# A change to a kernel

A Trainium2 kernel in raw Bass. Each change is traced through the code before it is run; then its result is given, and at the end why.

## The inputs

From the reference program:

~~~python
D_MODEL = 1024
BATCH = 1
SEQ = 512
DEPTH = 2
GRID_W = 64
CTX_LEN = 256
N_MIXERS = 2
N_ATTN_LAYERS = (DEPTH + N_MIXERS - 1) // N_MIXERS
N_RET_LAYERS = DEPTH // N_MIXERS
HEAD_DIM = 64
N_HEADS = D_MODEL // HEAD_DIM
N_KV_HEADS = N_HEADS // 4
GQA_GROUP = N_HEADS // N_KV_HEADS
WINDOW = 128
ATTN_BLOCK = 128
ATTN_PROJ = (N_HEADS + 2 * N_KV_HEADS) * HEAD_DIM
RET_HEADS = D_MODEL // 256
RET_QK_DIM = D_MODEL // RET_HEADS
RET_V_DIM = 2 * D_MODEL // RET_HEADS
RET_VWIDTH = 2 * D_MODEL
RET_CHUNK = 128
RET_PROJ = 2 * D_MODEL + 2 * RET_VWIDTH
D_FF = -(-8 * D_MODEL // (3 * 256)) * 256
ROPE_BASE = 10000.0
EPS = 1e-6
NEG_INF = -1e30
HY_WIDTH = D_MODEL // 4
HY_GROUPS = 4
ATT_WIDTH = D_MODEL // 2
ATT_HEADS = 4
ATT_HEAD_DIM = ATT_WIDTH // (2 * ATT_HEADS)
POOL_WINDOWS = (2, 4, 8, 16)
POOL_WIDTH = D_MODEL - HY_WIDTH - ATT_WIDTH
POOL_GROUP = POOL_WIDTH // len(POOL_WINDOWS)
IN_WIDTH = 3 * HY_WIDTH + 3 * ATT_WIDTH + POOL_WIDTH
ROPE_THETA = 500000.0
def setup_inputs(seed=0):
    out = dict(first_inputs(seed))
    for name, value in second_inputs(seed + 1).items():
        if name != "x":
            out[name + "_2"] = value
    return out
def setup_inputs(seed=0):
    import zlib
    import numpy as np
    out = dict(_drawn_inputs(seed))
    spreads = {}
    factors = {'norm1_g': 4.291,
     'norm2_g': 4.164,
     'attn_q_norm': 8.0,
     'attn_k_norm': 8.0,
     'attn_sink': 8.0,
     'ret_gn_g': 6.874,
     'hy_conv_b_2': 3.981,
     'hy_fb1_2': 5.807,
     'hy_freq1_2': 5.002,
     'hy_fb2_2': 4.341,
     'hy_freq2_2': 5.056,
     'att_lq1_2': 8.0,
     'att_lk1_2': 4.78,
     'att_lk2_2': 9.41,
     'att_subln_g_2': 3.531,
     'pool_b_2': 7.455,
     'pool_scale_2': 3.926,
     'moe_bgc_2': 5.582,
     'moe_bgf_2': 28.236,
     'ple_bg_2': 27.55,
     'att_lq2_2': 3.278}
    for name, (base, spread) in spreads.items():
        noise = np.random.default_rng([zlib.crc32(name.encode()), seed]).standard_normal(out[name].shape)
        drawn = base * np.exp(spread * noise) if base else spread * noise
        out[name] = jnp.asarray(drawn.astype(out[name].dtype))
    for name, factor in factors.items():
        out[name] = (out[name] * factor).astype(out[name].dtype)
    return out
~~~

## The kernel

This version passes the check below. Parts that the changes do not touch are left out, as marked.

~~~python
import itertools
import math
from contextlib import ExitStack
import numpy as np
import concourse.bass as bass
from concourse import mybir
from concourse.alu_op_type import AluOpType as ALU
F32 = mybir.dt.float32
F32R = mybir.dt.float32r
ACT = mybir.ActivationFunctionType
AX = mybir.AxisListType
P = 128
# ... lines 13 to 64 left out
    def then_inc(self, sem, by):
        return self
# ... lines 67 to 69 left out
        self.e, self.met, self.at = e, {}, ()
    def wait_ge(self, sem, value):
        if self.met.get(sem.name, 0) < value:
            self.met[sem.name] = value
            if self.e is not None:
                self.e.wait_ge(sem, value)
# ... lines 76 to 79 left out
    def activation(self, *a, **k):
        return NOTHING if self.e is None else self.e.activation(*a, **k)
    def tensor_copy(self, *a):
        return NOTHING if self.e is None else self.e.tensor_copy(*a)
    def tensor_tensor(self, *a):
        return NOTHING if self.e is None else self.e.tensor_tensor(*a)
# ... lines 86 to 123 left out
    def done(self, *events, by=1):
        self.n += by
        for event in events:
            self.table[event] = self.n
        return self.sem, by
    def mark(self, event):
        self.table[event] = self.n
    def at(self, event):
        return self.sem, self.value(event)
# ... lines 133 to 138 left out
        self.aps, self.n, self.place, self.back, self.before = aps, 0, {}, {}, ()
# ... lines 140 to 154 left out
def build(nc, io, out):
    ctx = ExitStack()
    with ctx:
# ... lines 158 to 173 left out
        BF = sb("BF", [P, NB])
# ... lines 175 to 190 left out
        WG = sb("WG", [P, 2, 160], F32R)
# ... lines 192 to 207 left out
        XP = [(0, 0, S), (1, S, L)]
        XO = XP[:1]
        pe_done, act_done, dve_done, pool_done = (signal("s_" + n) for n in ("pe", "act", "dve", "pool"))
        prm_in, x_in, zero_out, placed, result_out = (signal(n) for n in ("l_prm", "l_x", "l_zero", "l_sc", "l_out"))
        const_in = {n: signal("l_" + n) for n in ("c_a", "c_f", "c_m", "pt0", "pt1")}
# ... lines 213 to 230 left out
        class Weights:
            def __init__(self):
# ... lines 233 to 240 left out
                for u, (name, i) in enumerate(UNITS):
# ... lines 242 to 247 left out
                    if not self.plain[u]:
                        if name.startswith("win") and i == 13:
                            p = 3
                        elif name == "ret" and i % 16 == 7:
# ... lines 252 to 300 left out
        def lo_upto(pool, event, last=len(UNITS)):
            while W.next_low < len(UNITS):
# ... lines 303 to 311 left out
                pool.tensor_tensor(lo, W.raw_aps[W.raw[u]], hi.bitcast(F32), ALU.subtract).then_inc(*pool_done.done(("lo", u)))
# ... lines 313 to 329 left out
        def act_constants(act, name, place, at, event):
            src = io[name]
            act.dma_start(BF[:, at:at + src.shape[1]], src).then_inc(*const_in[place].done(event, by=16))
        def take_bank(pe, name, n=512):
            o = bank.take(name)[:, 0:n]
            for count in bank.empty(name):
                pe.wait_ge(*count)
            return o
        def pe_project(pe, key, kt, parts, x, ready=None):
            outs = [take_bank(pe, key + (j,), n) for j, _, n in parts]
# ... lines 340 to 355 left out
        def pe_project_pair(pe, keys, parts, ready):
            outs = [[take_bank(pe, key + (j,), n) for j, _, n in parts] for key in keys]
            assert W.b == UB
            us = []
            for i, k in itertools.product(range(len(parts)), range(8)):
                j = parts[i][0]
                for z, key in enumerate(keys):
                    if i == k == 0:
                        us.append((next_unit(pe), W.u))
                    unit, u = us[z]
                    if z == 0:
                        for count in ready(k, j):
                            pe.wait_ge(*count)
                    events = [key + (j,), *([("unit", u)] if i == len(parts) - 1 else [])] if k == 7 else []
                    three(pe, outs[z][i], [x[:, k * P:(k + 1) * P] for x in unit], h_pair(k, j), k == 0, k == 7, events)
        def pe_outputs(pe, key, kt, parts, x, ready, order=None):
            order = order or range(kt)
            outs = [[take_bank(pe, key + (m, j), n) for j, _, n in parts] for m in range(2)]
# ... lines 374 to 398 left out
        def h_ready(s):
            return lambda k, j: [act_done.at(("hi", s, k, j)), (pool_done if k % 2 else dve_done).at(("lo", s, k, j))]
        def pe_tokens(pe, key, tl, us):
            j, c = (0, tl * P) if tl < 4 else (1, (tl - 4) * P)
            o = take_bank(pe, key)
# ... lines 404 to 425 left out
        def pe_mean(pe, s, j, n):
            o = take_bank(pe, ("mean", s, j), n)
# ... lines 428 to 435 left out
        def pe_root_turned(pe, s, j, n):
            o = take_bank(pe, ("rt", s, j), n)
# ... lines 438 to 443 left out
        def pe_root_spread(pe, s, j, n):
            o, r = take_bank(pe, ("rb", s, j), n), root_column(j, n)
# ... lines 446 to 481 left out
        def dve_norm_lo(dve, s, k, j, n, B):
# ... lines 483 to 485 left out
            dve.scalar_tensor_tensor(HS[j].lo[:, k, :], h, B[:, k:k + 1], HS[j].hf[:, k, :], ALU.add, ALU.subtract).then_inc(
# ... lines 487 to 495 left out
        def pool_norm(pool, s, k, j, n):
# ... lines 497 to 500 left out
            pool.tensor_tensor(HS[j].lo[:, k, :], h, HS[j].hf[:, k, :], ALU.subtract).then_inc(
# ... lines 502 to 569 left out
        def sp_ada(sp, a, b):
            for m in range(a, b):
                if m >= 40:
                    sp.wait_ge(*pe_done.at(("ada", m - 8)))
                elif m >= 32:
                    sp.wait_ge(*pe_done.at(("q", 7, 1)))
                elif m >= 19:
                    sp.wait_ge(*pe_done.at(("ada", m - 3)))
                elif m >= 12:
# ... lines 579 to 589 left out
        def pe_ada(pe):
# ... lines 591 to 593 left out
            for m in range(16):
                if m % 8 == 0:
                    take_bank(pe, ("ada", m // 8))
# ... lines 597 to 603 left out
        def pe_ada_turn(pe, b):
            if b < 2:
                take_bank(pe, ("adaT", b))
# ... lines 607 to 627 left out
        def act_ada(act):
# ... lines 629 to 646 left out
            act_constants(act, "c_l0", "c_a", 0, "c_l0")
# ... lines 648 to 691 left out
        def dve_ada1(dve, m):
            dve.wait_ge(*const_in["c_f"].at("crow"))
# ... lines 694 to 733 left out
        ONER = WG[:, 0, 0:P]
# ... lines 735 to 749 left out
        def pe_head(pe, key, ks):
            if ks[0] == 0:
                for j, _, n in XP:
                    take_bank(pe, key + (j,), n)
            pe_project_to(pe, [bank.of(key + (j,))[:, 0:n] for j, _, n in XP], key, 8, XP, h_pair, h_ready("att"), ks)
        def pe_head_pair(pe, keys):
            outs = [[take_bank(pe, key + (j,), n) for j, _, n in XP] for key in keys]
            assert W.b == UB
            units = []
            for z, k in PAIR_ORDER:
# ... lines 760 to 763 left out
                for j, _, n in XP:
                    for count in h_ready("att")(k, j) if z == 0 else ():
# ... lines 766 to 801 left out
        def pe_head_mean(pe, key):
            i = HEADS.index(key)
            for j, _, n in XP:
                if i < 4:
                    take_bank(pe, ("hm", key, j), n)
# ... lines 807 to 840 left out
        def pool_keys(pool, m):
# ... lines 842 to 845 left out
            for r in (0, 64):
                for h in (0, 64):
                    g = 2 * m + h // 64
                    pool.wait_ge(*pool_done.now())
                    pool.tensor_tensor(KLL[r:r + 64, g, :], f[h:h + 64, :], KHF[h:h + 64, g, :], ALU.subtract).then_inc(
# ... lines 851 to 860 left out
        def pool_queries(pool, g, m):
# ... lines 862 to 864 left out
            pool.tensor_tensor(QS[64:128, m, :], f[0:64, :], QF[0:64, m, :], ALU.subtract).then_inc(*pool_done.done())
            pool.wait_ge(*pool_done.now())
            pool.tensor_tensor(QS[0:64, 2 + m, :], f[64:128, :], QF[64:128, 2 + m, :], ALU.subtract).then_inc(
                *pool_done.done(("queries", g, m)))
            pool.wait_ge(*pool_done.now())
        def dve_head(dve, key):
            i = HEADS.index(key)
            for j, _, n in XP:
# ... lines 873 to 877 left out
                elif i >= 6:
# ... lines 879 to 894 left out
        def pool_head(pool, key):
            i = HEADS.index(key)
            q1, sq = hn(i, "q1", 0), hn(i, "sq", 0)
            pool.wait_ge(*const_in["c_a"].at("c_l0"))
# ... lines 899 to 915 left out
        def pe_max(pe, g, it):
# ... lines 917 to 924 left out
            elif g:
# ... lines 926 to 954 left out
        def pe_values(pe, g, t):
# ... lines 956 to 962 left out
            elif jt == 0 and blk == 1 and g:
# ... lines 964 to 1024 left out
        def pe_ada_pair(pe, m):
            if m == 24:
                pe.wait_ge(*act_done.at(("ada", 2)))
            elif m == 32:
# ... lines 1029 to 1031 left out
            elif m == 40:
# ... lines 1033 to 1036 left out
        def pe_next_head(pe, g, m, ks):
# ... lines 1038 to 1044 left out
            pe_project_to(pe, [PS[:, 6, :], PS[:, 7, 0:L]], key, 8, XP, h_pair, h_ready("att"), ks)
# ... lines 1046 to 1051 left out
        def pe_att_out(pe, g, m):
# ... lines 1053 to 1061 left out
            elif m == 0:
                pe.wait_ge(*dve_done.at(("sv", g, 5)))
                pe.wait_ge(*act_done.at(("hrr", ("q", 2 * g + 3), 0)))
            elif m == 1:
# ... lines 1066 to 1077 left out
        def act_att(act):
            act.wait_ge(*const_in["c_a"].at("c_l0"))
# ... lines 1080 to 1313 left out
        def pool_fold(pool, g, blk):
            o, c = OP[g][0 if blk < 4 else 1], blk * P - (0 if blk < 4 else S)
            pool.wait_ge(*act_done.at(("o", g, blk)))
            pool.tensor_tensor(o.lo[:, :, c:c + P], SV[blk % 2].rearrange("p (a q) -> p a q", a=2), o.hf[:, :, c:c + P],
                               ALU.subtract).then_inc(*pool_done.done(("o", g, blk)))
# ... lines 1319 to 1324 left out
        def pe_ff(pe, s, i, parts, following):
            rms_pe(pe, s, parts)
            for c, nf in enumerate(CHUNKS):
                for f in range(nf):
                    if c == f == 0:
                        pe_project_pair(pe, [(s, "gate", 0, 0), (s, "up", 0, 0)], parts, h_ready(s))
# ... lines 1331 to 1338 left out
        def act_ff(act, s, i, parts, before, following, square):
            rms_act(act, s, parts, AB[i][1][1], before)
            act_table(act, ACT.Silu)
            for c, nf in enumerate(CHUNKS):
                for f in range(nf):
                    if s == "ff0":
                        act_zero_rows(act, sum(CHUNKS[:c]) + f)
                        if c == 0 and f == 1:
                            act.wait_ge(*const_in["c_f"].at("crow"))
# ... lines 1348 to 1413 left out
        def pool_ff(pool, s, i, parts, before):
            rms_pool(pool, s, parts, before)
            for c, nf in enumerate(CHUNKS):
                for f in range(nf):
                    for j, _, n in parts:
                        lo_upto(pool, (s, "gate", c, f, j))
                    for j, _, n in parts:
                        pool.wait_ge(*act_done.at((s, "act", c, f, j)))
                        pool.tensor_tensor(A_PAIR[j].lo[:, f, :], act_ring.of((s, c, f, j))[:, 0:n], A_PAIR[j].hf[:, f, :],
                                           ALU.subtract).then_inc(*pool_done.done((s, "act", c, f, j)))
# ... lines 1424 to 1450 left out
        def pe_ret(pe):
            rms_pe(pe, "ret", XP)
            for h in range(4):
                for isk, m in ret_qk():
                    parts = XP if isk else XO
                    if h or isk:
                        pe_project(pe, ("rqk", h, isk, m), 8, parts, h_pair, h_ready("ret") if h == 0 and m == 0 else None)
                    elif m == 0:
                        pe_project_pair(pe, [("rqk", 0, 0, 0), ("rqk", 0, 0, 1)], XO, h_ready("ret"))
# ... lines 1460 to 1467 left out
                for e in range(4):
                    o = take_bank(pe, ("ro", h, e))
# ... lines 1470 to 1475 left out
                for m in range(4):
                    pe_project(pe, ("rg", h, m), 8, XO, h_pair)
                    if m < 2:
                        name = ("rmean", "rvar")[m]
                        o = take_bank(pe, (name, h))
# ... lines 1481 to 1484 left out
                pe_outputs(pe, ("ret", "out", h), 4, XO, lambda k, j: YP.pair(k), lambda k, j: [pool_done.at(("ry", h, k))])
                pe_done.mark(("y used", h))
        def pe_ret_scores(pe, h):
            for j in range(6):
                o, c = take_bank(pe, ("rs", h, j)), j * P
# ... lines 1490 to 1502 left out
        def dve_rot_low(dve, h, isk, m):
            f, low = rot_low(isk, m)
            dve.wait_ge(*act_done.at(("rhi", h, isk, m)))
            dve.tensor_tensor(low, f, (kHF if isk else qHF)[:, m, 0:S], ALU.subtract).then_inc(*dve_done.done(("rlo", h, isk, m)))
# ... lines 1507 to 1510 left out
        def pool_ret_scores(pool, h, js):
            for j in js:
                pool.wait_ge(*act_done.at(("st", h, j)))
                pool.tensor_tensor(sLow[:, j, :], ST[:, j, :], sHF[:, j, :], ALU.subtract).then_inc(*pool_done.done(("st", h, j)))
        def dve_ret_values(dve, h, half):
            c = half * 256
            for tl in range(6):
                key = ("rv", h, half, tl)
                dve.wait_ge(*act_done.at(key))
                dve.tensor_tensor(vLow[:, tl, c:c + 256], bank.of(key)[:, 0:256], vHF[:, tl, c:c + 256], ALU.subtract).then_inc(
# ... lines 1521 to 1598 left out
        def dve_ret(dve):
# ... lines 1600 to 1603 left out
            for h in range(4):
                own()
                for isk, m in ret_qk():
# ... lines 1607 to 1616 left out
                    if isk:
# ... lines 1618 to 1620 left out
                        dve.tensor_tensor(kcLow[:, m, :], bank.of(key)[:, 0:L], kHF[:, m, S:T_ALL], ALU.subtract).then_inc(
# ... lines 1622 to 1651 left out
                for e in range(4):
                    dve.tensor_tensor(OS[e], OS[e], bank.of(("rmean", h)), ALU.subtract).then_inc(*dve_done.done(("rc", h, e)))
# ... lines 1654 to 1684 left out
        def dve_decays(dve, dl, own):
# ... lines 1686 to 1712 left out
            dve.wait_ge(*const_in["c_a"].at("c_l1"))
        def pool_ret(pool):
            rms_pool(pool, "ret", XP, "ff0")
            for h in range(4):
# ... lines 1717 to 1740 left out
                for e in range(4):
# ... lines 1742 to 1746 left out
                    pool.tensor_tensor(YP.lo[:, e, :], OS[e], YP.hf[:, e, :], ALU.subtract).then_inc(
# ... lines 1748 to 1752 left out
        def pe_layer_norm(pe, s):
            o = take_bank(pe, ("mu", s))
# ... lines 1755 to 1759 left out
        def pe_variance(pe, s):
            o = take_bank(pe, ("mean", s, 0))
# ... lines 1762 to 1775 left out
        def dve_layer_norm(dve, s, g, b, before):
            dve.wait_ge(*pe_done.at(("mu", s)))
            dve.wait_ge(*dve_done.now())
            for k in range(8):
                dve.tensor_tensor(X[:, k, :], X[:, k, :], bank.of(("mu", s)), ALU.subtract).then_inc(*dve_done.done(("c", s, k)))
# ... lines 1781 to 1794 left out
        def h_stage(i):
            return "ln0" if i == 0 else ("ln2", 0)
# ... lines 1797 to 1799 left out
        pw, lq, wg = BF[:, 2056:2312], BF[:, 2312:2568], BF[:, 2568:2728]
        VK = BF[:, 2728:6824].rearrange("p (a b c) -> p a b c", a=4, b=2)
# ... lines 1802 to 1810 left out
        YF = [RTX[:, a + 256 * m:a + 256 * m + 256] for a in (8192, 12288) for m in range(4)]
        x0 = XF[:, 3096:4120].rearrange("p (a t) -> p a t", a=2)
        vT = XF[:, 4120:5144].rearrange("p (a t) -> p a t", a=2)
        Y2 = Pair(8192, 8, S)
        rn, la, subg = SM[:, 488:490], SM[:, 490:494], SM[:, 494:495]
        nlam = la[:, 3:4]
        mx2, nm2, ss2, rs2 = (SM[:, 496 + 4 * k:500 + 4 * k] for k in range(4))
        vn = SM[:, 512:1024]
        HID = [(scr(0)[0:64, :], scr(1)[0:64, :]), (scr(2)[0:64, :], scr(3)[0:64, :])]
        FILT, FSQ = [scr(4), scr(6)], [scr(5), scr(7)]
        ROT = [(scr(0), scr(1)), (scr(2), scr(3))]
        CONV = scr(8)
        POOLED = [(scr(4), scr(5), scr(6)), (scr(7), scr(8), scr(4))]
        FTV, FTT = XF[:, 5144:5656], XF[:, 5656:5912]
        HYO = [k2[:, 2, :], k2[:, 3, :]]
        AT2, ON, ORR = [scr(5), scr(7)], [scr(4), scr(6)], [scr(8), scr(8), scr(8), scr(1)]
        OM = [PS[:, b, :] for b in (1, 1, 5, 6)]
        AR = [RTX[:, a + 512 * q:a + 512 * q + 512] for a, n in ((16384, 4), (10240, 2), (14336, 2)) for q in range(n)]
        PB = [uflat[:, 512 * k:512 * k + 512] for k in range(6)]
        FORWARD_AT = {1: [(0, 0), (0, 2)], 2: [(1, 0), (1, 2)], 4: [(2, 0), (2, 2)], 5: [(3, 0), (3, 2)], 6: [(4, 0)], 7: [(4, 2)],
                      8: [(5, 0)], 9: [(5, 2)], 11: [(6, 0)], 12: [(6, 2)], 13: [(7, 0)], 14: [(7, 2)]}
        FORWARD_END = {1: 0, 2: 1, 4: 2, 5: 3, 7: 4, 9: 5, 12: 6, 14: 7}
        QK_AT = {0: 3, 3: 7}
        FORWARD_BANK = (1, 2, 3, 0, 2, 0, 2, 0)
        def forward_bank(n):
            return PS[:, FORWARD_BANK[n], :]
        def back_bank(c):
            return PS[:, (0, 2)[c], :]
        def unit_of(name, j):
            return UNITS.index((name, j))
        def turned_at(it):
            return [divmod(it - 6, 4)] if 6 <= it < 18 else []
        def valued_at(it):
            return [divmod(it - 7, 4)] if 7 <= it < 18 else []
# ... lines 1845 to 1862 stand in the diff
                us = [next_unit(pe), next_unit(pe)]
                for tl in range(4):
                    pe_tokens(pe, ("vt2", i, half, tl), tl, us)
                pe_done.mark(("unit", W.u - 1))
                pe_done.mark(("unit", W.u))
            for c in range(2):
                for k in range(4):
                    o = take_bank(pe, ("vkT", i, c, k))
                    pe.wait_ge(*dve_done.at(("vT", i)))
# ... lines 1872 to 1877 stand in the diff
                pe_project(pe, ("qk", i, m), 8, XO, h_pair)
            pe_attention2(pe, i)
            pe_done.mark(("h used", h_stage(i)))
            pe_outputs(pe, ("wo", i), 8, XO, lambda k, j: Y2.pair(k), lambda k, j: [pool_done.at(("y", i, k))], OUT_ORDER)
        def pe_hidden(pe, i, z, x):
            o = take_bank(pe, ("fh", i, z))
            if z:
                pe.wait_ge(*act_done.at(("fs", i, 0)))
            pe.matmul(o[0:64, :], fws[z], x, True, True).then_inc(*pe_done.done(("fh", i, z)))
        def pe_filter(pe, i, k):
            o = take_bank(pe, ("fk", i, k))
            pe.wait_ge(*act_done.at(("fs", i, 1)))
            pe.matmul(o, HID[1][1][:, k * P:k * P + P], fw3, True, True).then_inc(*pe_done.done(("fk", i, k)))
            if k:
                pe_filter_sums(pe, i, k - 1)
            if k == 3:
                pe_filter_sums(pe, i, 3)
        def pe_filter_sums(pe, i, k):
            pe.wait_ge(*act_done.at(("fq", i, k)))
            o = bank.of(("fsum", i))
            for c in range(2):
                for fb in range(2):
                    col = 16 * c + 4 * fb + k
                    t = pe.matmul(o[:, col:col + 1], FSQ[k % 2][:, fb * 256 + c * P:fb * 256 + c * P + P], ONE, True, True)
            t.then_inc(*pe_done.done(("fsum", i, k)))
        def pe_alternate(pe, i):
            pe.wait_ge(*act_done.at(("vk", i)))
            pe.wait_ge(*pool_done.at(("vk", i, 3)))
            for k in range(4):
                t = pe.matmul(PS[0:1, 0, :], ALT, VK[:, k, 0, :], k == 0, k == 3)
            t.then_inc(*pe_done.done(("alt", i)))
        def pe_forward(pe, i, n, a):
            m, cs = n // 2, n % 2
            if cs == a == 0:
# ... lines 1912 to 1922 left out
            for k in range(a, a + 2):
                t = pe.matmul(forward_bank(n), u[:, (4 * cs + k) * P:(4 * cs + k + 1) * P], VK[:, k, cs, :], k == 0, k == 3)
# ... lines 1925 to 1986 left out
            pe_value2(pe, i, 3, 3)
            pe_mean2(pe, i, 3)
            pe.wait_ge(*act_done.at(("or", i, 3)))
            pe.wait_ge(*dve_done.at(("hread", i, 1)))
        def turn_bank(h, j):
            return PS[:, 7 if h == 3 and j % 2 else 1, :]
        def pe_turn2(pe, i, h, j):
            tb = turn_bank(h, j)
            if h == j == 0:
                pe.wait_ge(*dve_done.at(("ft", i, 0)))
            elif h < 3:
                pe.wait_ge(*act_done.at(("aT", i, h, j - 1) if j else ("aT", i, h - 1, 3)))
            else:
                pe.wait_ge(*act_done.at(("aT", i, 3, j - 2) if j >= 2 else ("aT", i, 2, 3)))
            if j == 2 and h in (1, 2):
                pe.wait_ge(*act_done.at(("or", i, h - 1)))
            for q in range(4):
                pe.wait_ge(*dve_done.at(("mix", i, 4 * h + q)))
                t = pe.transpose(tb[:, q * P:q * P + P], AR[(4 * h + q) % 8][:, j * P:j * P + P], IDT[:, :])
            t.then_inc(*pe_done.done(("aT", i, h, j)))
        def pe_value2(pe, i, h, j):
            pe.wait_ge(*act_done.at(("aT", i, h, j)))
            pe.wait_ge(*act_done.at(("v2", i, h // 2, j)))
            if j == 0:
                pe.wait_ge(*(act_done.at(("oc", i, h - 1)) if h else dve_done.at(("ft", i, 1))))
            pe.matmul(PS[:, 3, :], vv[:, j, h * P:h * P + P], AT2[j % 2], j == 0, j == 3).then_inc(*pe_done.done(("pv2", i, h, j)))
        def pe_mean2(pe, i, h):
            if h < 2:
                pe.wait_ge(*act_done.at(("aT", i, h + 1, 1)))
            pe.wait_ge(*act_done.at(("osq", i, h)))
            pe.matmul(OM[h], MEAN[128][:, :], ORR[h], True, True).then_inc(*pe_done.done(("om", i, h)))
        def act_put(act, i, k, x, *counts):
            for count in counts:
# ... lines 2020 to 2041 stand in the diff
            for half in range(2):
                for tl in range(4):
                    key = ("vt2", i, half, tl)
                    hi_upto(act, key, unit_of(f"wqa{i}", 1))
                    act.wait_ge(*pe_done.at(key))
                    act.activation(vv[:, tl, half * 256:half * 256 + 256], bank.of(key)[:, 0:256], ACT.Copy).then_inc(
                        *act_done.done(("v2", i, half, tl)))
                    bank.give(key, act_done.now())
            hi_upto(act, ("vt2", i, 1, 3), unit_of(f"wqa{i}", 1))
            for c in range(2):
                for k in range(4):
                    o = bank.of(("vkT", i, c, k))[:, 0:P]
                    act.wait_ge(*pe_done.at(("vkT", i, c, k)))
                    act.activation(VK[:, k, 0, c * P:c * P + P], o, ACT.Copy).then_inc(*act_done.done())
                    act.activation(VK[:, k, 1, c * P:c * P + P], o, ACT.Copy).then_inc(*act_done.done(("vk", i)))
                    bank.give(("vkT", i, c, k), act_done.now())
            for m in (1, 5):
                act_rot(act, i, m, bank.of(("qk", i, m, 0)))
                bank.give(("qk", i, m, 0), act_done.now())
            for c in range(2):
                act_put(act, i, 6 + c, POOLED[c][2], dve_done.at(("y", i, 6 + c)))
            act.wait_ge(*dve_done.at(("la", i)))
            act.activation(la[:, 0:2], la[:, 0:2], ACT.Exp).then_inc(*act_done.done(("la", i)))
            for m in (2, 6):
                act_rot(act, i, m, bank.of(("qk", i, m, 0)), unit_of(f"wqk{i}", 0))
                bank.give(("qk", i, m, 0), act_done.now())
            for it in range(18):
                for h, j in turned_at(it):
                    act_turned(act, i, h, j)
                if it < 16:
                    for c in range(2):
                        q = 2 * (it % 2) + c
                        if it >= 3:
# ... lines 2075 to 2106 left out
            act.dma_start(LTB, io["c_m"]).then_inc(*const_in["c_m"].done(("c_m", i), by=16))
            act.wait_ge(*pe_done.at(("aT", i, 3, 3)))
            for z in range(2):
                act.dma_start(PTS[z], io[f"pt{i}"][:, z, :]).then_inc(*const_in[f"pt{z}"].done(("pt", i), by=16))
# ... lines 2111 to 2119 left out
        def act_hidden(act, i, z):
            act.wait_ge(*dve_done.at(("fa", i, z)))
            act.activation(HID[z][1], HID[z][0], ACT.Sin).then_inc(*act_done.done(("fs", i, z)))
        def act_filter(act, i, k):
            act.wait_ge(*dve_done.at(("fw", i, k)))
            if k >= 2:
                act.wait_ge(*pe_done.at(("fsum", i, k - 2)))
            act.activation(FSQ[k % 2], FILT[k % 2], ACT.Square).then_inc(*act_done.done(("fq", i, k)))
            if k == 3:
                act.wait_ge(*dve_done.at(("rn", i)))
                act.activation(rn, rn, ACT.Sqrt, bias=EPS6).then_inc(*act_done.done(("rn", i)))
        def rot_before(i, m):
            return m - 1 if m not in (0, 4) else None
        def act_rot(act, i, m, x, last=len(UNITS)):
            hi_upto(act, ("qk", i, m, 0), last)
            act.wait_ge(*pe_done.at(("qk", i, m, 0)))
            b = rot_before(i, m)
            if b is not None:
                act.wait_ge(*pool_done.at(("qk", i, b)))
            act.activation(rot_set(m)[0], x, ACT.Copy).then_inc(*act_done.done(("qk", i, m)))
        def act_turned(act, i, h, j):
            if h or j >= 2:
                act.wait_ge(*pe_done.at(("pv2", i, h, j - 2) if j >= 2 else ("pv2", i, h - 1, j + 2)))
            act.wait_ge(*pe_done.at(("aT", i, h, j)))
            act.activation(AT2[j % 2], turn_bank(h, j), ACT.Copy).then_inc(*act_done.done(("aT", i, h, j)))
        def act_output(act, i, h):
            o = ON[h % 2]
            act.wait_ge(*pool_done.at(("y", i, h) if h >= 2 else ("y", i, 7 - h)))
            act.wait_ge(*pe_done.at(("pv2", i, h, 3)))
            act.activation(o, PS[:, 3, :], ACT.Copy).then_inc(*act_done.done(("oc", i, h)))
            act.wait_ge(*act_done.now())
            if 0 < h < 3:
                act.wait_ge(*dve_done.at(("y", i, 1 + h)))
            if h == 3:
                act.wait_ge(*pool_done.at(("qk", i, 3)))
            act.activation(ORR[h], o, ACT.Square).then_inc(*act_done.done(("osq", i, h)))
        def act_mean(act, i, h):
            act.wait_ge(*pe_done.at(("om", i, h)))
            act.activation(ORR[h], OM[h], ACT.Sqrt, bias=EPS5).then_inc(*act_done.done(("or", i, h)))
        def dve_mix(dve, i):
            lam = 0.8 - 0.6 * math.exp(-0.3 * i)
            def own():
# ... lines 2162 to 2168 stand in the diff
                dve.wait_ge(*pe_done.at(("fk", i, k)))
                if k >= 2:
                    dve.wait_ge(*act_done.at(("fq", i, k - 2)))
                    dve.wait_ge(*pool_done.at(("vk", i, k - 2)))
                dve.tensor_tensor(FILT[k % 2], bank.of(("fk", i, k)), WIN[:, k, :], ALU.mult).then_inc(
                    *dve_done.done(("fw", i, k)))
                bank.give(("fk", i, k), dve_done.now())
            dve.wait_ge(*pe_done.at(("fsum", i, 3)))
            for c in range(2):
                dve.reduce_sum(rn[:, c:c + 1], bank.of(("fsum", i))[:, 16 * c:16 * c + 8]).then_inc(
                    *dve_done.done(("rn", i)))
            bank.give(("fsum", i), dve_done.now())
            dve.wait_ge(*act_done.at(("rn", i)))
            dve.reciprocal(rn, rn).then_inc(*dve_done.done())
            dve.wait_ge(*pool_done.at(("edges", i)))
            for c in range(6):
                w = [pc("cw", 18 * i + 6 * k + c) for k in range(3)]
                o = x0[:, c, :] if c < 2 else CONV
                dve.wait_ge(*act_done.at(("u", i, c)))
                dve.tensor_scalar(o, uh[:, c, 0:512], w[0], pc("cb", 6 * i + c), ALU.mult, ALU.add).then_inc(*dve_done.done())
                own()
                dve.scalar_tensor_tensor(o, uh[:, c, 1:513], w[1], o, ALU.mult, ALU.add).then_inc(*dve_done.done())
                own()
                dve.scalar_tensor_tensor(o, uh[:, c, 2:514], w[2], o, ALU.mult, ALU.add).then_inc(*dve_done.done())
                own()
                if 2 <= c < 4:
                    dve.tensor_copy(vT[:, c - 2, :], o).then_inc(*dve_done.done())
                if c >= 4:
# ... lines 2197 to 2202 stand in the diff
                dve_rot(dve, i, m)
            for c in range(2):
                dve_pooled(dve, i, c)
            for m in (1, 5):
                dve_rot(dve, i, m)
            for z in range(2):
                dve.tensor_tensor_reduce(SM[:, 1028:1092], lq[:, 128 * z:128 * z + 64], lq[:, 128 * z + 64:128 * z + 128],
                                         1.0, 0.0, ALU.mult, ALU.add, la[:, z:z + 1]).then_inc(*dve_done.done(("la", i)))
                own()
            dve.wait_ge(*act_done.at(("la", i)))
            dve.scalar_tensor_tensor(la[:, 2:3], la[:, 0:1], -1.0, la[:, 1:2], ALU.mult, ALU.add).then_inc(*dve_done.done())
            own()
            dve.tensor_scalar(nlam, la[:, 2:3], -lam, None, ALU.add).then_inc(*dve_done.done())
            dve.tensor_scalar(subg, pc("sub", i), 1.0 - lam, None, ALU.mult).then_inc(*dve_done.done())
            own()
            for m in (2, 6):
                dve_rot(dve, i, m)
            for it in range(18):
                if it < 16:
                    q, z = 2 * (it % 2), 4 + 2 * (it % 2)
                    dve.wait_ge(*pe_done.at(("s2", i, it, 1)))
                    dve.reduce_max(mx2[:, q:q + 2], PS[:, z:z + 2, :]).then_inc(*dve_done.done())
                    own()
                    if it >= 2:
                        dve.wait_ge(*act_done.at(("exp2", i, it - 2, 1)))
                    dve.tensor_scalar(nm2[:, q:q + 2], mx2[:, q:q + 2], -0.125, None, ALU.mult).then_inc(
                        *dve_done.done(("nm2", i, it)))
                if 1 <= it <= 16:
                    n, q = it - 1, 2 * ((it - 1) % 2)
                    dve.wait_ge(*act_done.at(("exp2", i, n, 1)))
                    if n >= 2:
                        dve.wait_ge(*pool_done.at(("p1", i, n - 2)))
                    own()
# ... lines 2236 to 2263 left out
        def dve_frequencies(dve, i, m):
# ... lines 2265 to 2275 left out
            dve.tensor_tensor(YF[m], YF[m], FTT, ALU.subtract).then_inc(*dve_done.done())
# ... lines 2277 to 2303 left out
        def dve_hidden(dve, i, z):
            a, k = HID[z]
# ... lines 2306 to 2325 left out
        def dve_pooling(dve, i, c):
# ... lines 2327 to 2339 left out
            dve.tensor_tensor(B[:, a0:a0 + 513], A[:, a0 - 1:a0 + 512], A[:, a0:a0 + 513], ALU.add).then_inc(*dve_done.done())
            own()
            if c == 0:
                dve.tensor_copy(R[0:64, :], B[0:64, a0:a0 + 512]).then_inc(*dve_done.done())
            dve.tensor_tensor(A[:, a0 - 1:a0 + 514], B[:, a0 - 2:a0 + 513], B[:, a0:a0 + 515], ALU.add).then_inc(
                *dve_done.done())
            own()
            if c == 0:
                dve.tensor_copy(R[64:128, :], A[64:128, a0:a0 + 512]).then_inc(*dve_done.done())
            else:
                dve.tensor_tensor(B[:, a0 - 3:a0 + 516], A[:, a0 - 5:a0 + 514], A[:, a0 - 1:a0 + 518], ALU.add).then_inc(
                    *dve_done.done())
                own()
                dve.tensor_copy(R[0:64, :], B[0:64, a0:a0 + 512]).then_inc(*dve_done.done())
                dve.tensor_tensor(R[64:128, :], B[64:128, a0 - 4:a0 + 508], B[64:128, a0 + 4:a0 + 516], ALU.add).then_inc(
                    *dve_done.done())
            own()
            dve.tensor_tensor(R, R, ICN[:, c, :], ALU.mult).then_inc(*dve_done.done())
            own()
            dve.tensor_tensor(R, R, raw, ALU.subtract).then_inc(*dve_done.done(("pm", i, c)))
        def dve_pooled(dve, i, c):
            y = POOLED[c][2]
            dve.wait_ge(*pe_done.at(("pw", i, c)))
            dve.tensor_scalar(y, bank.of(("pw", i, c)), pc("pb", 2 * i + c), pc("psc", 2 * i + c), ALU.add, ALU.mult).then_inc(
                *dve_done.done(("y", i, 6 + c)))
            bank.give(("pw", i, c), dve_done.now())
        def pool_put(pool, i, k, x):
            pool.wait_ge(*act_done.at(("y", i, k)))
            pool.tensor_tensor(Y2.lo[:, k, :], x, Y2.hf[:, k, :], ALU.subtract).then_inc(*pool_done.done(("y", i, k)))
        def pool_rot(pool, i, m, last=len(UNITS)):
            s1, s2 = rot_set(m)
            lo_upto(pool, ("qk", i, m, 0), last)
            pool.wait_ge(*dve_done.at(("qk", i, m)))
            pool.tensor_tensor(s1, s1, COS2, ALU.mult).then_inc(*pool_done.done())
# ... lines 2374 to 2395 stand in the diff
                pool_rot(pool, i, m)
            for half in range(2):
                for tl in range(4):
                    lo_upto(pool, ("vt2", i, half, tl))
            for m in (1, 5):
                pool_rot(pool, i, m)
            for c in range(2):
                pool_put(pool, i, 6 + c, POOLED[c][2])
            for m in (2, 6):
                pool_rot(pool, i, m, unit_of(f"wqk{i}", 0))
            for it in range(18):
                if 1 <= it <= 16:
                    n, q = it - 1, 2 * ((it - 1) % 2) + 1
                    p = PB[(2 * n + 1) % 6]
                    pool.wait_ge(*dve_done.at(("rs2", i, n)))
                    pool.tensor_scalar(p, p, rs2[:, q:q + 1], 1.0, ALU.mult, ALU.mult).then_inc(*pool_done.done(("p1", i, n)))
                if it - 1 in QK_AT:
                    pool_rot(pool, i, QK_AT[it - 1])
                if it in (13, 17):
                    h = (it - 13) // 4
                    pool_put(pool, i, 2 + h, ON[h])
            lo_upto(pool, ("back", i, 2), unit_of(f"wout{i}", 0))
            for c in range(2):
                pool_put(pool, i, c, HYO[c])
            lo_upto(pool, ("back", i, 3), unit_of(f"wout{i}", 1))
            for h in (2, 3):
                pool_put(pool, i, 2 + h, ON[h % 2])
            for m in range(8):
                lo_upto(pool, ("wo", i, m, 0))
        LTB = XF[:, 5912:6073]
        UNIT, TURN, AWAY = LTB[:, 128:129], LTB[:, 129:145], LTB[:, 145:161]
        PT = Pair(16384, 2, S)
        PTS = [BF[:, 4776 + 512 * z:5288 + 512 * z] for z in range(2)]
        LGS = scr(4)
# ... lines 2430 to 2444 left out
        def pe_embed(pe, i, m):
            if m:
                pe_project(pe, ("eg", i, m), 8, XO, h_pair)
            pe_project(pe, ("ep", i, m), 2, XO, lambda k, j: PT.pair(k), lambda k, j: [pool_done.at(("pt", i, k))])
# ... lines 2449 to 2470 left out
        def pe_route(pe, i):
            s = ("ln1", i)
            o = take_bank(pe, ("lg", i))
            pe.wait_ge(*pool_done.at(("wg", i)))
            gate = take_bank(pe, ("eg", i, 0, 0))
            for k in range(8):
                for count in h_ready(s)(k, 0):
                    pe.wait_ge(*count)
                three(pe, o[0:20, :], [WG[:, z, 20 * k:20 * k + 20] for z in range(2)], HS[0].pair(k), k == 0, k == 7,
# ... lines 2480 to 2482 left out
            o = take_bank(pe, ("lgT", i))
# ... lines 2484 to 2491 left out
            o = take_bank(pe, ("pl", i))
            pe.wait_ge(*const_in["c_m"].at(("c_m", i)))
# ... lines 2494 to 2497 left out
            for tl in range(4):
                for z in range(2):
                    o = take_bank(pe, ("tk", i, tl, z))
# ... lines 2501 to 2506 left out
            o = take_bank(pe, ("un", i))
# ... lines 2508 to 2517 left out
        def act_route(act, i):
# ... lines 2519 to 2522 left out
            for z in range(2):
                act.wait_ge(*const_in[f"pt{z}"].at(("pt", i)))
# ... lines 2525 to 2545 left out
        def dve_route(dve, i):
# ... lines 2547 to 2555 left out
            def first_max(dst, src, mxv):
# ... lines 2557 to 2562 left out
                for c in range(1, 4):
                    tt(v4(dst)[:, :, c], v4(dst)[:, :, c], nf, ALU.mult)
                    own()
                    if c < 3:
                        tt(nf, nf, v4(dst)[:, :, c], ALU.subtract)
# ... lines 2568 to 2575 left out
            tt(v4(e16), LGT[:, :, 0:4], gmx.unsqueeze(2).to_broadcast([P, 4, 4]), ALU.subtract, ("e16", i))
# ... lines 2577 to 2592 left out
            tt(w2, m2, m1, ALU.subtract, ("w2", i))
# ... lines 2594 to 2620 left out
            dve.wait_ge(*const_in["c_m"].at(("c_m", i)))
# ... lines 2622 to 2652 left out
            tt(size, upto, sums, ALU.subtract)
# ... lines 2654 to 2672 left out
            ts(after[:, 0, :], ranks[0][:, 7:23], found[:, 1:2], -float(len(PLACES)), ALU.subtract, ALU.is_le)
# ... lines 2674 to 2707 left out
        def pool_route(pool, i):
            for z in range(2):
                pool.wait_ge(*act_done.at(("pt", i, z)))
                pool.tensor_tensor(PT.lo[:, z, :], PTS[z], PT.hf[:, z, :], ALU.subtract).then_inc(*pool_done.done(("pt", i, z)))
# ... lines 2712 to 2797 left out
        def pe_turn_block(pe, i, n):
            for z in range(2):
                o = take_bank(pe, ("xt", i, n, z))
# ... lines 2801 to 2804 left out
        def pe_way_in(pe, i, n):
            o = take_bank(pe, ("wi", i, n))
# ... lines 2807 to 2813 left out
        def pe_turn_hidden(pe, i, n):
            o = take_bank(pe, ("at", i, n))
# ... lines 2816 to 2819 left out
        def pe_way_out(pe, i, n):
            if n + 2 < NQ:
                pe_turn_block(pe, i, n + 2)
            o = [take_bank(pe, ("eo", i, n, z)) for z in range(2)]
# ... lines 2824 to 2842 left out
        def pe_end(pe, i):
            pe.wait_ge(*dve_done.at(("x", ("ln2", i), 7)))
            for tl in range(4):
                for z in range(2):
                    o = take_bank(pe, ("xw", i, tl, z))
# ... lines 2848 to 2850 left out
            if i == 0:
                banks = [take_bank(pe, ("xn", i, k)) for k in range(8)]
            for tl in range(4):
                if i and tl % 2 == 0:
                    banks = [take_bank(pe, ("xn", i, tl // 2, n)) for n in range(4)]
# ... lines 2856 to 2903 left out
        def act_experts(act, i):
            act.wait_ge(*dve_done.at(("route", i)))
            act.at = act.registers(f"at{i}_", EXA[:, 3 * NQ:4 * NQ], NQ, [max(PLACES)] * NQ)
            for n, u in STEPS:
# ... lines 2908 to 2910 left out
                elif u == 1 and n >= 2:
                    act_way_out(act, i, n - 2)
                elif u == 3 and n:
                    act_hidden_turned(act, i, n - 1)
                elif u == 5 and n + 1 < NQ:
# ... lines 2916 to 2922 left out
            for tl in range(4):
# ... lines 2924 to 2932 left out
                if i == 0 and tl == 2:
# ... lines 2934 to 2936 left out
                    act_constants(act, "c_21", "c_a", 0, ("c_2", 1))
# ... lines 2938 to 2960 left out
        def dve_experts(dve, i):
            dve.wait_ge(*dve_done.at(("route", i)))
            dve.at = dve.registers(f"at{i}_", EXA[:, NQ:3 * NQ], 2 * NQ, [max(PLACES)] * 2 * NQ)
            for n, u in STEPS:
# ... lines 2965 to 2967 left out
                elif (n, u) == (NQ - 1, 4):
                    dve_way_in(dve, i, n)
                elif u == 0 and n >= 2:
# ... lines 2971 to 3051 left out
        def pe_program(pe):
# ... lines 3053 to 3057 left out
            pe_ff(pe, "ff1", 1, XO, "ln0")
# ... lines 3059 to 3064 left out
        def act_program(act):
            act_ada(act)
            act_att(act)
            act_constants(act, "c_l1", "c_a", 0, "c_l1")
# ... lines 3069 to 3071 left out
            act_constants(act, "c_20", "c_a", 0, ("c_2", 0))
            act_constants(act, "c_f0", "c_f", 6824, ("c_f", 0))
            act_ff(act, "ff1", 1, XO, "ret", "ln0", False)
            act_layer_norm(act, "ln0", ln_parts("ln0", 0)[1], "ff1")
            for i in range(2):
                act_mix(act, i)
                act_layer_norm(act, ("ln1", i), ln_parts("ln1", i)[1], h_stage(i))
# ... lines 3079 to 3083 left out
        def dve_program(dve):
# ... lines 3085 to 3089 left out
            dve_ff(dve, "ff1", 1, XO, "ret", "ret", "ln0", False)
            dve_layer_norm(dve, "ln0", *ln_parts("ln0", 0), "ff1")
            for i in range(2):
                dve_mix(dve, i)
                dve_layer_norm(dve, ("ln1", i), *ln_parts("ln1", i), h_stage(i))
# ... lines 3095 to 3098 left out
        def pool_program(pool):
# ... lines 3100 to 3103 left out
            pool_ff(pool, "ff1", 1, XO, "ret")
            pool_layer_norm(pool, "ln0", "ff1")
            for i in range(2):
                pool_mix(pool, i)
                pool_layer_norm(pool, ("ln1", i), h_stage(i))
# ... lines 3109 to 3143 left out
def shape_constants():
# ... lines 3145 to 3193 left out
    c["c_2"] = np.concatenate([cos, sin, *icn, alt, np.zeros((P, 7))], 1).astype(f)
# ... lines 3195 to 3233 left out
def layouts(a):
# ... lines 3235 to 3255 left out
    for n, (at, w) in PCOLS.items():
# ... lines 3257 to 3277 left out
    for i in range(2):
# ... lines 3279 to 3299 left out
        g[f"c_2{i}"] = cat([c2["c_2"], pws[i].reshape(2, P, P).transpose(1, 0, 2).reshape(P, 256),
# ... lines 3301 to 3303 left out
    g.update({k: v for k, v in c2.items() if k not in ("c_2", "c_f")})
# ... lines 3305 to 3320 left out
~~~

## The check

Each version is built for the chip and then run in the instruction-level simulator with its race detector on. The run must end, and the outputs must be finite and agree with the reference within bounds. A version can fail by a data race, a semaphore race, a deadlock, NaN or inf, wrong values, a read of memory that it has not written, or a refusal by the build. The simulator fills memory that was never written with NaN and refuses most reads of bytes that still belong to an earlier tile. The race detector takes semaphore waits and drains, with what follows from them, as order. Queue order serves between TensorE's matmuls and transposes, except in the row-tile case below; on another engine it does not order a compute instruction's write after an earlier compute instruction's read, whatever the distance. It also counts as data races, when nothing orders them, two engines on one PSUM bank and 32-partition quadrant, reads included; two matmuls from different row tiles of one tiling mode into one bank and quadrant; and two Pool instructions in which different Q7 cores both read or both write the same 16 partitions, the cores being counted from each operand's start partition. A wait on an engine's compute instruction covers its earlier compute instructions. Most reads of SBUF or PSUM bytes last written under another tensor's name are refused, padding included.

## Change 1, to the kernel above

~~~diff
--- before.py
+++ after.py
@@ -1845,18 +1845,20 @@
         def rot_set(m):
             return ROT[int(m >= 4)]
         def pe_mix(pe, i):
+            pe_project_pair(pe, [("u", i, 0), ("u", i, 1)], XO, h_ready(h_stage(i)))
             pe.wait_ge(*const_in["c_f"].at(("c_f", i)))
-            pe.wait_ge(*const_in["c_a"].at(("c_2", i)))
             pe_hidden(pe, i, 0, ZT)
-            pe_project_pair(pe, [("u", i, 0), ("u", i, 1)], XO, h_ready(h_stage(i)))
-            pe_hidden(pe, i, 1, HID[0][1])
             for m in range(2, 6):
                 pe_project(pe, ("u", i, m), 8, XO, h_pair)
                 if m == 2:
+                    pe_hidden(pe, i, 1, HID[0][1])
                     take_bank(pe, ("fsum", i))
-                pe_filter(pe, i, m - 2)
+                else:
+                    pe_filter(pe, i, m - 3)
             for c in range(2):
                 pe_project(pe, ("pu", i, c), 8, XO, h_pair)
+                if c == 0:
+                    pe_filter(pe, i, 3)
             for m in (0, 4):
                 pe_project(pe, ("qk", i, m), 8, XO, h_pair)
             for half in range(2):
@@ -1872,6 +1874,7 @@
                     pe.transpose(o[:, 0:P], vT[:, c, k * P:k * P + P], IDT[:, :]).then_inc(*pe_done.done(("vkT", i, c, k)))
             for c in range(2):
                 o = take_bank(pe, ("pw", i, c))
+                pe.wait_ge(*const_in["c_a"].at(("c_2", i)))
                 pe.wait_ge(*dve_done.at(("pm", i, c)))
                 pe.matmul(o, pw[:, c * P:c * P + P], POOLED[c][1], True, True).then_inc(*pe_done.done(("pw", i, c)))
             for m in (1, 5, 2, 6):
@@ -2020,22 +2023,23 @@
                 act.wait_ge(*count)
             act.activation(Y2.hi[:, k, :], x, ACT.Copy).then_inc(*act_done.done(("y", i, k)))
         def act_mix(act, i):
-            act.wait_ge(*const_in["c_a"].at(("c_2", i)))
-            act.activation(WG[:, 0, :], wg, ACT.Copy).then_inc(*act_done.done(("wg", i)))
             act.wait_ge(*zero_out.at("all"))
             act_table(act, ACT.Sin)
-            act_hidden(act, i, 0)
             for m in range(6):
                 hi_upto(act, ("u", i, m, 0))
                 act.wait_ge(*pe_done.at(("u", i, m, 0)))
                 act.activation(uh[:, m, 1:513], bank.of(("u", i, m, 0)), ACT.Copy).then_inc(*act_done.done(("u", i, m)))
                 bank.give(("u", i, m, 0), act_done.now())
-                if m == 1:
-                    act_hidden(act, i, 1)
-                elif m >= 2:
-                    act_filter(act, i, m - 2)
+                if m in (1, 2):
+                    act_hidden(act, i, m - 1)
+                elif m >= 3:
+                    act_filter(act, i, m - 3)
+            act.wait_ge(*const_in["c_a"].at(("c_2", i)))
+            act.activation(WG[:, 0, :], wg, ACT.Copy).then_inc(*act_done.done(("wg", i)))
             for c in range(2):
                 hi_upto(act, ("pu", i, c, 0))
+                if c == 0:
+                    act_filter(act, i, 3)
             for m in (0, 4):
                 act_rot(act, i, m, bank.of(("qk", i, m, 0)))
                 bank.give(("qk", i, m, 0), act_done.now())
@@ -2162,7 +2166,6 @@
                 dve.wait_ge(*dve_done.now())
             dve.wait_ge(*pool_done.at(("lo", h_stage(i), 7, 0)))
             dve.wait_ge(*const_in["c_f"].at(("c_f", i)))
-            dve.wait_ge(*const_in["c_a"].at(("c_2", i)))
             for z in range(2):
                 dve_hidden(dve, i, z)
             for k in range(4):
@@ -2197,6 +2200,7 @@
                     dve.tensor_tensor(vT[:, c - 4, :], vT[:, c - 4, :], o, ALU.mult).then_inc(*dve_done.done(("vT", i)))
                 own()
             dve.wait_ge(*pool_done.at(("vk", i, 3)))
+            dve.wait_ge(*const_in["c_a"].at(("c_2", i)))
             for c in range(2):
                 dve_pooling(dve, i, c)
             for m in (0, 4):
@@ -2374,22 +2378,25 @@
             pool.tensor_tensor(s2, s2, SIN2, ALU.mult).then_inc(*pool_done.done())
             pool.wait_ge(*pool_done.now())
             pool.tensor_tensor((q2 if m < 4 else k2)[:, m % 4, :], s1, s2, ALU.add).then_inc(*pool_done.done(("qk", i, m)))
+        def pool_filter(pool, i, k):
+            a, b = FILT[k % 2][:, 0:256], FILT[k % 2][:, 256:512]
+            pool.wait_ge(*dve_done.at(("fw", i, k)))
+            pool.tensor_tensor(VK[:, k, 0, 256:512], a, b, ALU.add).then_inc(*pool_done.done())
+            pool.tensor_tensor(VK[:, k, 1, 256:512], a, b, ALU.subtract).then_inc(*pool_done.done(("vk", i, k)))
         def pool_mix(pool, i):
-            pool.wait_ge(*act_done.at(("wg", i)))
-            pool.tensor_tensor(WG[:, 1, :], wg, WG[:, 0, :].bitcast(F32), ALU.subtract).then_inc(*pool_done.done(("wg", i)))
             pool.wait_ge(*dve_done.at(("h", h_stage(i), 7, 0)))
             pool.memset(uh[:, :, 0:1], 0.0).then_inc(*pool_done.done())
             pool.memset(uh[:, :, 513:514], 0.0).then_inc(*pool_done.done(("edges", i)))
             for m in range(6):
                 lo_upto(pool, ("u", i, m, 0))
-                if m >= 2:
-                    k = m - 2
-                    a, b = FILT[k % 2][:, 0:256], FILT[k % 2][:, 256:512]
-                    pool.wait_ge(*dve_done.at(("fw", i, k)))
-                    pool.tensor_tensor(VK[:, k, 0, 256:512], a, b, ALU.add).then_inc(*pool_done.done())
-                    pool.tensor_tensor(VK[:, k, 1, 256:512], a, b, ALU.subtract).then_inc(*pool_done.done(("vk", i, k)))
+                if m >= 3:
+                    pool_filter(pool, i, m - 3)
+            pool.wait_ge(*act_done.at(("wg", i)))
+            pool.tensor_tensor(WG[:, 1, :], wg, WG[:, 0, :].bitcast(F32), ALU.subtract).then_inc(*pool_done.done(("wg", i)))
             for c in range(2):
                 lo_upto(pool, ("pu", i, c, 0))
+                if c == 0:
+                    pool_filter(pool, i, 3)
             for m in (0, 4):
                 lo_upto(pool, ("qk", i, m, 0))
             for m in (0, 4):
~~~

### Trace

1. The hunks, in order.
 - pe_mix: `pe_project_pair` goes first and loses the c_2 wait ahead of it. `pe_hidden` 1 moves after u2. Filters 0 to 2 follow u3, u4 and u5. Filter 3 follows pu0. PSUM ring order changes.
 - pe_mix, pw loop: the `c_2` wait is added before `pw` is read.
 - act_mix: `act_hidden` z now follows u1 and u2. Filters 0 to 2 follow u3 to u5. The WG copy follows the u loop. Filter 3 follows `hi_upto` of pu0.
 - dve_mix: the `c_2` wait leaves the front.
 - dve_mix: that wait returns before `dve_pooling`.
 - pool_mix: the new helper `pool_filter` is called after u3, u4 and u5 and after pu0. The WG low part moves behind the u loop.

2. Constants first. Does anything of `c_2` get read before its wait? The shape constants list it as cos, sin, icn and alt, and the layout adds pw. BF columns 2056 to 2728 hold pw, lq and wg. On PE, pw is read after the new wait, and `ALT` in `pe_alternate` comes later on the same queue. On ACT, wg is read after its own wait. On Pool, wg and COS2 come behind `act_done.at(("wg", i))`, which follows ACT's wait. On DVE, ICN and lq are read after the moved wait. The definitions of ZT, fws and WIN are left out; PE and DVE still wait on `c_f` before them. The printed lines leave no uncovered read.

3. The hidden chain. PE issues u0, u1, fh0, u2 and then fh1, which waits `("fs", i, 0)`. ACT copies u0 and u1, then runs hidden 0, which waits `("fa", i, 0)` from DVE, produced from fh0. Next comes u2, then hidden 1, which needs fh1. PE issues fh1 after u2, and fh1 needs only fs0, already in front on ACT. No cycle arises here. `take_bank` of `("fh", i, 1)` and its peers falls to the ring check in step 6.

4. The filter chain by events alone.
 - First trip: PE issues u3, then fk0 after fs1. DVE writes `FILT[0]` and signals fw0. ACT at m = 3 has copied u3 and squares into `FSQ[0]`. Pool at m = 3 adds and subtracts into VK.
 - Middle trip, k = 2: ACT waits `("fsum", i, 0)`, issued by PE inside `pe_filter` 1. DVE fw2 waits fq0 and vk0, both already ahead. This is consistent.
 - Last trip, k = 3: ACT has run `hi_upto` for pu0 and Pool has run `lo_upto` for pu0 before their own filter 3, so PE can finish pu0. After fk3, ACT needs fw3 and fsum 1. Then PE issues fsum 2 and, after fq3, fsum 3. DVE reduces, signals rn, and ACT takes the square root. Events alone close.

5. The other moved memory. POOLED reuses scr 4 to 8. DVE enters pooling only after `("vk", i, 3)`, and it has earlier waited `("fsum", i, 3)`, which follows fq3, so the FILT and FSQ readers have ended. `FILT[k % 2]` is rewritten only after fq and vk of k − 2. WG[:,1] on Pool still waits for ACT's copy. The new Pool helper is the old operations under a name, on SBUF only, with legal float32 operands.

6. Now the PSUM ring. Does the new take order ask for a bank whose holder cannot yet release it? `take_bank` does `o = bank.take(name)[:, 0:n]`, then `for count in bank.empty(name): pe.wait_ge(*count)`. The ring keeps `aps`, a counter `n`, `place` and `back`; the body is left out. PSUM has 8 banks in the Trainium skill's page on the Partial Sum Buffer, and `banks = [take_bank(pe, ("xn", i, k)) for k in range(8)]` holds eight at once. With a counter over eight slots, take t shares a slot with take t − 8.

7. The old order, counting from the start of pe_mix: fh0 = 0, u0 = 1, u1 = 2, fh1 = 3, u2 = 4, fsum = 5, fk0 = 6, u3 = 7, fk1 = 8, u4 = 9, fk2 = 10, u5 = 11, fk3 = 12, pu0 = 13. Slot 5 is next taken by pu0 at 13. By then PE has issued fsum 3 inside `pe_filter(pe, i, 3)`, so DVE's `bank.give(("fsum", i), dve_done.now())` can come. The old order fits exactly.

8. The new order: u0 = 0, u1 = 1, fh0 = 2, u2 = 3, fh1 = 4, fsum = 5, u3 = 6, fk0 = 7, u4 = 8, fk1 = 9, u5 = 10, fk2 = 11, pu0 = 12, fk3 = 13. XO has one part, so each projection takes one bank. Now fk3 is eight takes after fsum and gets fsum's bank.

9. Following that wait: `pe_filter` begins with `o = take_bank(pe, ("fk", i, k))`. At k = 3 PE waits for DVE's give of fsum. DVE gives it only after `dve.wait_ge(*pe_done.at(("fsum", i, 3)))` and the two `reduce_sum`. That fsum 3 is issued by `pe_filter_sums(pe, i, 3)`, later in the same PE call, and it waits `("fq", i, 3)`. That needs fw3, which needs fk3, the matmul PE has not issued. DVE itself stops earlier, at `dve.wait_ge(*pe_done.at(("fk", i, k)))` for k = 3. PE waits on DVE and DVE on PE, for ever.

10. The other ring neighbours: u4 = 8 reuses u0's slot, given by ACT after its copy; fk1 = 9 reuses u1's; u5 = 10 reuses fh0's; fk2 = 11 reuses u2's; pu0 = 12 reuses fh1's. Each holder's release precedes those trips. After fk3 the totals match the old order, so the fixed banks used later see the same ring positions.

11. Weighing: constants, SBUF reuse and event order close. The ring conflict at fk3 holds on every schedule if the ring is a plain counter over eight banks, which the old order's exact fit supports; its body is not printed. The forecast is a hang, in the first mixer layer.

Verdict before the run: it deadlocks (chance of passing: 10 in 100).

### Result

The version deadlocked.

~~~text
DeadlockException: Deadlock detected!
simulate(): machine quiescent with 55 timeline(s) still parked — deadlock:
  core 0 I-21492: parked on SemWait { wait: SyncWait { sync_type: semaphore, id: 102, ant_name: Some("s_dve"), wait_mode: sem_ge_imm, wait_value: Some(1156), wait_reg: None }, receive_overhead_ns: 29 }
  core 0 I-30538: parked on SemWait { wait: SyncWait { sync_type: semaphore, id: 100, ant_name: Some("s_pe"), wait_mode: sem_ge_imm, wait_value: Some(959), wait_reg: None }, receive_overhead_ns: 11 }
  core 0 I-35433: parked on SemWait { wait: SyncWait { sync_type: semaphore, id: 102, ant_name: Some("s_dve"), wait_mode: sem_ge_imm, wait_value: Some(1154), wait_reg: None }, receive_overhead_ns: 35 }
[cut]
~~~

## Trying a fix

Step 9 found it. The waits differ by two: 1156 fits PE waiting for fsum's release after both `reduce_sum`, 1154 fits a reader of fw3, and `s_pe` 959 fits DVE waiting for fk3. The message names no engines and is cut. Taking fsum after u3 separates its slot from fk3's.

~~~diff
--- before.py
+++ after.py
@@ -1853,6 +1853,7 @@
                 if m == 2:
                     pe_hidden(pe, i, 1, HID[0][1])
-                    take_bank(pe, ("fsum", i))
                 else:
+                    if m == 3:
+                        take_bank(pe, ("fsum", i))
                     pe_filter(pe, i, m - 3)
             for c in range(2):
~~~

Now u3 is take 5 and fsum take 6, before its first matmul inside filter 1. Take 13, fk3, reuses u3's bank, which ACT gives after its copy. Take 14, pu1, reuses fsum's after fsum 3 is issued. Totals stay the same, so the fixed banks should keep their positions. The remaining risk is a fault behind this one: the left-out weight lines under the moved filters, or a reader of the later constants. Chance of passing: 83 in 100.

The patched version passed the check.

The pass confirms that taking fsum after u3 breaks the cycle, and shows no second fault behind it in this check; the patched version was not run on a chip. It cures the fault: one take moves, no wait is added, and every moved filter, hidden step and constant wait of the change stays. The weight lines that the forecast named as a risk are left out, so only the pass speaks for them. No other printed place needs mending.

## Why change 1 failed

The rule comes from the code's bank waits: a take waits for the release of its slot's last holder, so that release must not depend on work PE issues after the take. Before the change, fk3 was take 12 and fsum's slot came round only with pu0 at 13, after fsum 3. The Trainium skill's page on debugging hangs names unsatisfiable semaphore waits as a cause, so a chip would hang too; not run there.

The trace in hindsight. The forecast was right. Steps 8 and 9 decided it, and both orders in steps 7 and 8 hold when recounted, as do the reuses in step 10.

Steps 6 and 11 rested on the unprinted ring body. The deadlock, the two-count gap in the message and the pass of the patched version, which moves only the fsum take, all fit a ring of eight slots. Step 2's place for `pe_alternate` and step 3's account of `("fa", i, 0)` rest on lines left out; the patched version shows no failure there.

To carry over. When a change reorders takes from a bank ring, recount the takes while a long-lived bank is held, and check that the take landing on its slot again does not come before the instructions its release depends on.
